# A change to a kernel

A Trainium2 kernel in Tile. Each change is traced through the code before it is run; then its result is given, and at the end why.

## The inputs

From the reference program:

~~~python
D_MODEL = 1024
BATCH = 1
SEQ = 512
DEPTH = 2
HEAD_DIM = 64
HGRN_WIDTH = D_MODEL // 4
HGRN_HEADS = HGRN_WIDTH // HEAD_DIM
HGRN_CHUNK = 64
FOURIER_WIDTH = D_MODEL // 4
FOURIER_GROUPS = FOURIER_WIDTH // HEAD_DIM
ATTN_WIDTH = D_MODEL // 2
ATTN_HEADS = ATTN_WIDTH // HEAD_DIM
MIX_WIDTH = HGRN_WIDTH + FOURIER_WIDTH + ATTN_WIDTH
DILATED_PATTERNS = ((128, 1), (512, 4), (2048, 16))
ROPE_THETA = 10000.0
D_FF = 4 * D_MODEL
RMS_EPS = 1e-6
NEG_BIG = -1e30
IN_SPLITS = (HGRN_WIDTH, HGRN_WIDTH, HGRN_WIDTH, HGRN_WIDTH, HGRN_WIDTH, FOURIER_WIDTH, ATTN_WIDTH, ATTN_WIDTH, ATTN_WIDTH)
IN_WIDTH = sum(IN_SPLITS)
SPLIT_POINTS = [sum(IN_SPLITS[:i + 1]) for i in range(len(IN_SPLITS) - 1)]
kernel_name = "hybrid_hgrn2_fnet_dilated_attn_encoder"
_drawn_inputs = setup_inputs
def setup_inputs(seed: int = 0) -> dict:
    key = jax.random.key(seed)
    ks = jax.random.split(key, 10)
    f32 = jnp.float32
    x = jax.random.normal(ks[0], (BATCH, SEQ, D_MODEL), f32)
    positions = jnp.broadcast_to(jnp.arange(SEQ, dtype=jnp.int32)[None, :], (BATCH, SEQ))
    attn_norm_w = 1.0 + 0.02 * jax.random.normal(ks[1], (DEPTH, D_MODEL), f32)
    w_in = jax.random.normal(ks[2], (DEPTH, D_MODEL, IN_WIDTH), f32) * D_MODEL ** -0.5
    hgrn_lower_bounds = 0.5 * jax.random.normal(ks[3], (DEPTH, 2, HGRN_WIDTH), f32)
    w_out = jax.random.normal(ks[4], (DEPTH, MIX_WIDTH, D_MODEL), f32) * MIX_WIDTH ** -0.5
    mlp_norm_w = 1.0 + 0.02 * jax.random.normal(ks[5], (DEPTH, D_MODEL), f32)
    w_up = jax.random.normal(ks[6], (DEPTH, D_MODEL, D_FF), f32) * D_MODEL ** -0.5
    w_down = jax.random.normal(ks[7], (DEPTH, D_FF, D_MODEL), f32) * D_FF ** -0.5
    final_norm_w = 1.0 + 0.02 * jax.random.normal(ks[8], (D_MODEL,), f32)
    return {"x": x, "positions": positions, "attn_norm_w": attn_norm_w, "w_in": w_in,
            "hgrn_lower_bounds": hgrn_lower_bounds, "w_out": w_out, "mlp_norm_w": mlp_norm_w,
            "w_up": w_up, "w_down": w_down, "final_norm_w": final_norm_w}
def setup_inputs(seed=0):
    import zlib
    import numpy as np
    out = dict(_drawn_inputs(seed))
    spreads = {}
    factors = {'attn_norm_w': 3.82, 'hgrn_lower_bounds': 5.764, 'final_norm_w': 2.994}
    for name, (base, spread) in spreads.items():
        noise = np.random.default_rng([zlib.crc32(name.encode()), seed]).standard_normal(out[name].shape)
        drawn = base * np.exp(spread * noise) if base else spread * noise
        out[name] = __import__('jax').numpy.asarray(drawn.astype(out[name].dtype))
    for name, factor in factors.items():
        out[name] = (out[name] * factor).astype(out[name].dtype)
    return out
~~~

## The kernel

This version passes the check below.

~~~python
import itertools
import math
from contextlib import ExitStack
import numpy as np
import concourse.bacc as bacc
import concourse.bass as bass
import concourse.tile as tile
from concourse import mybir
from concourse.bass_utils import run_bass_kernel_spmd
F32 = mybir.dt.float32
FR = mybir.dt.float32r
I32 = mybir.dt.int32
U8 = mybir.dt.uint8
AF = mybir.ActivationFunctionType
OP = mybir.AluOpType
PSUM = bass.MemoryType.PSUM
DRAM = bass.MemoryType.DRAM
D = 1024
S = 512
DEPTH = 2
DFF = 4096
P = 128
KT = D // P
EPS = 1e-6
NEG = -1e30
MAGIC = 12582912.0
NLEV = 5
COLD = 258
LN = (3.0, 3.5, 8.0)
LH = (8.0, 5.0, 2.0, 3.0, 1.0, 2.5)
LA = (2.5, 3.0, 0.8, 1.6, 0.8)
LM = 2.0
HP = 400
DEEP = 2
START = "ho{}1"
QUANT = 4
BUFS = {"g": 26, "pt": 4, "th": 3, "tq": 3, "ta": 5, "rs": 6, "fss": 4, "ast": 6, "hw": 2,
        "wraw": 3, "wh": 2, "wl": 2, "xh": 1, "xl": 1, "rb": 1, "rr": 1, "pre": 2}
PBUFS = {"mm": 2, "sc": 1, "tr": 2}
ROUND = ("mm", "sc0", "sc1", "mm", "sc2", "sc3")
def _split12(a):
    a = np.asarray(a, np.float64)
    m, e = np.frexp(a)
    h = np.ldexp(np.rint(m * 4096.0), e - 12)
    l = (a - h).astype(np.float32).astype(np.float64)
    m, e = np.frexp(l)
    l = np.ldexp(np.rint(m * 4096.0), e - 12)
    return h.astype(np.float32), l.astype(np.float32)
def _constants():
    c = {}
    cf = np.zeros((P, 132), np.float32)
    cf[:, :128] = np.eye(P)
    cf[:, 128] = 1.0 / D
    cf[:64, 129] = 1.0 / 64
    cf[64:, 130] = 1.0 / 64
    inv = (10000.0 ** (-np.arange(0, 64, 2) / 64)).astype(np.float32)
    cf[:, 131] = np.tile(inv, 4)
    c["c_misc"] = cf
    u = np.arange(896)[None, :] - 384
    p = np.arange(P)[:, None]
    d = np.abs(u - p)
    cnt = (d <= 64).astype(int) + ((d % 4 == 0) & (d <= 256)) + (d % 16 == 0)
    lnc = np.full((P, 896), NEG, np.float32)
    lnc[cnt > 0] = np.log(cnt[cnt > 0].astype(np.float64)).astype(np.float32)
    c["c_lnc"] = lnc
    sel = np.zeros((P, 4, P), np.float32)
    for ch in range(4):
        for f in range(32):
            sel[32 * ch + f, ch, f::32] = 1.0
    c["c_sel"] = sel
    m = np.zeros((P, NLEV, 32), np.float32)
    s = (np.arange(P) % 32)[:, None]
    t = np.arange(32)[None, :]
    for lv in range(NLEV):
        b = 1 << lv
        m[:, lv] = (s // (2 * b) == t // (2 * b)) & (s // b != t // b)
    c["c_mask"] = m
    k = np.arange(64)
    ang = 2 * np.pi * (np.outer(k, k) % 64) / 64
    d1 = np.zeros((P, 2, P))
    for g in range(2):
        d1[64 * g:64 * g + 64, 0, 64 * g:64 * g + 64] = np.cos(ang) / 8.0
        d1[64 * g:64 * g + 64, 1, 64 * g:64 * g + 64] = np.sin(ang) / 8.0
    c["c_d1"] = np.stack(_split12(d1))
    tt = np.arange(S)
    sidx = np.arange(COLD)
    ang = 2 * np.pi * (np.outer(tt, sidx) % S) / S
    c2 = np.stack([np.cos(ang), np.sin(ang)]) / math.sqrt(S)
    c2 = c2.reshape(2, 4, P, COLD).transpose(0, 2, 1, 3)
    h, l = _split12(c2)
    c["c_d2"] = np.ascontiguousarray(np.stack([h[0], l[0], h[1], l[1]]).reshape(4, P, 4 * COLD))
    return c
def _inv2pi_parts():
    num = 159154943091895335768883763372514362034459645740456448747667344058896797634226535
    den = 10 ** len(str(num))
    out, tot = [], 0
    for sh in (14, 12, 12, 12, 12):
        num <<= sh
        q = num // den
        num -= q * den
        tot += sh
        out.append(float(q) * 2.0 ** (-tot))
    return out
class Trunk:
    def __init__(self, ctx, tc, t):
        self.tc, self.nc, self.t = tc, tc.nc, t
        pool = lambda name, bufs, **kw: ctx.enter_context(tc.tile_pool(name=name, bufs=bufs, **kw))
        self.cp = pool("cp", 1)
        self.ps = pool("ps", 1, space=PSUM)
        self.dr = pool("dr", 2, space=DRAM)
        self.clk = 0.0
        self.evt = {}
        self.wlist = self.weight_order()
        self.wnext = []
        self.fresh = []
        self.run()
    def mm(self, out, a, b, **kw):
        n = 1
        for d in out.shape[1:]:
            n *= d
        rate = 2400.0 * (128 // a.shape[0]) if b.dtype == FR else 600.0 * 128.0 / max(32, out.shape[0])
        self.clk += max(n / rate, 0.026)
        self.nc.tensor.matmul(out, a, b, **kw)
    def tp(self, out, a, ident):
        self.clk += 0.107
        self.nc.tensor.transpose(out, a, ident)
    def weave(self, streams):
        live = [[g, 0.0] for g in streams]
        while live:
            while self.fresh:
                live.insert(0, [self.fresh.pop(), 0.0])
            times = [self.evt.get(w, 1e9) if isinstance(w, str) else w for _, w in live]
            i = next((i for i, w in enumerate(times) if w <= self.clk), None)
            if i is None:
                i = min(range(len(live)), key=lambda j: times[j])
                assert times[i] < 1e9, [w for _, w in live]
                self.clk = times[i]
            try:
                live[i][1] = next(live[i][0])
            except StopIteration:
                live.pop(i)
    def psum(self, tag, name):
        if tag[:2] == "sc":
            return self.four[:, int(tag[2]), :]
        return self.ps.tile([P, 512], F32, tag=tag, name=name, bufs=PBUFS[tag])
    def quad(self, name):
        return self.ps.tile([P, 4, 512], F32, tag="sc", name=name, bufs=PBUFS["sc"])
    def buf(self, tag, shape, name, dt=F32):
        return self.cp.tile(shape, dt, tag=tag, name=name, bufs=BUFS[tag])
    def xk(self, k):
        return self.x[k // 2][:, k % 2, :]
    def setup(self):
        nc, cp, t = self.nc, self.cp, self.t
        self.one = cp.tile([P, 1], F32, name="one")
        nc.vector.memset(self.one, 1.0)
        self.preload(AF.Exp, self.one)
        self.nw = cp.tile([P, 2, DEPTH, KT], F32, name="nw")
        nc.gpsimd.dma_start(self.nw, t["nw"])
        lbp = cp.tile([P, DEPTH, 4], F32, name="lbp")
        nc.gpsimd.dma_start(lbp, t["lb"])
        self.lower_bounds(lbp)
        self.new_x("in")
        self.prefetch([lambda: nc.sync.dma_start(self.xk(0), t["x"][:, 0, :]), None])
        for k in range(1, KT):
            nc.sync.dma_start(self.xk(k), t["x"][:, k, :])
        self.misc = cp.tile([P, 132], F32, name="misc")
        nc.sync.dma_start(self.misc, t["c_misc"])
        self.ident = self.misc[:, 0:128]
    def preload(self, func, src):
        nc = self.nc
        self.nc.scalar.activation(self.buf("pre", [P, 1], f"pre{len(self.wlist)}_{func.name}"), src, func)
    def setup_mixers(self):
        nc, cp, t = self.nc, self.cp, self.t
        self.lnc = cp.tile([P, 896], F32, name="lnc")
        self.mask = cp.tile([P, NLEV, 32], U8, name="mask")
        pos_i = self.buf("tq", [P, P], "pos_i", I32)
        for c in range(4):
            nc.gpsimd.dma_start(pos_i[32 * c:32 * c + 32], t["pos"][c:c + 1, :].to_broadcast([32, P]))
        mf = self.buf("tq", [P, NLEV, 32], "mask_f")
        nc.sync.dma_start(mf, t["c_mask"])
        sel = self.buf("g", [P, 4, P], "sel")
        nc.sync.dma_start(sel, t["c_sel"])
        nc.sync.dma_start(self.lnc, t["c_lnc"])
        nc.vector.tensor_copy(self.mask, mf)
        self.fresh.append(self.rope_tables(pos_i, sel))
    def new_x(self, name):
        self.x = [self.buf("g", [P, 2, S], f"x_{name}{i}") for i in range(KT // 2)]
    def lower_bounds(self, lbp):
        nc, cp = self.nc, self.cp
        m = cp.tile([P, 4], F32, name="lbm")
        e = cp.tile([P, DEPTH, 4], F32, name="lbe")
        r = cp.tile([P, 4], F32, name="lbr")
        self.lb = cp.tile([P, DEPTH, 4], F32, name="lbv")
        self.oml = cp.tile([P, DEPTH, 4], F32, name="oml")
        nc.vector.tensor_tensor(m, lbp[:, 0], lbp[:, 1], op=OP.max)
        nc.vector.tensor_tensor(e, lbp, m[:, None, :].to_broadcast([P, DEPTH, 4]), op=OP.subtract)
        nc.scalar.activation(e, e, AF.Exp)
        nc.vector.tensor_tensor(r, e[:, 0], e[:, 1], op=OP.add)
        nc.vector.reciprocal(r, r)
        nc.vector.tensor_tensor(e, e, r[:, None, :].to_broadcast([P, DEPTH, 4]), op=OP.mult)
        nc.vector.tensor_tensor(self.lb[:, 0], e[:, 0], e[:, 0], op=OP.subtract)
        nc.vector.tensor_tensor(self.lb[:, 1], e[:, 0], e[:, 1], op=OP.add)
        nc.vector.tensor_tensor(self.lb[:, 1], self.lb[:, 1], e[:, 0], op=OP.subtract)
        nc.vector.tensor_scalar(self.oml, self.lb, -1.0, 1.0, op0=OP.mult, op1=OP.add)
    def rope_tables(self, pos_i, sel):
        nc, cp = self.nc, self.cp
        v = nc.vector
        tl = self.buf("g", [P, 8, P], "rope_t")
        ang, acc, prod, rnd, a2 = (tl[:, i, :] for i in range(5))
        trig = tl[:, 5:7, :]
        a1 = self.buf("g", [P, P], "rope_a1", FR)
        v.tensor_copy(ang, pos_i)
        v.tensor_scalar(ang, ang, self.misc[:, 131:132], None, op0=OP.mult)
        v.tensor_copy(a1, ang)
        a1 = a1.bitcast(F32)
        v.tensor_tensor(a2, ang, a1, op=OP.subtract)
        c = _inv2pi_parts()
        v.tensor_scalar(acc, a1, c[4], None, op0=OP.mult)
        for a, k in ((a2, 3), (a1, 3), (a2, 2)):
            v.scalar_tensor_tensor(acc, a, c[k], acc, op0=OP.mult, op1=OP.add)
        for a, k in ((a1, 2), (a2, 1), (a1, 1), (a2, 0), (a1, 0)):
            v.tensor_scalar(prod, a, c[k], None, op0=OP.mult)
            v.tensor_scalar(rnd, prod, MAGIC, MAGIC, op0=OP.add, op1=OP.subtract)
            v.tensor_tensor(prod, prod, rnd, op=OP.subtract)
            v.tensor_tensor(acc, acc, prod, op=OP.add)
        rope = self.buf("g", [P, 2, S], "rope")
        self.rope = self.dr.tile([P, 2, S], F32, tag="drope", name="drope", bufs=1)
        for i, off in enumerate((0.25, 0.0)):
            if off:
                v.tensor_scalar(prod, acc, off, None, op0=OP.add)
            else:
                v.tensor_copy(prod, acc)
            for _ in range(2):
                v.tensor_scalar(rnd, prod, MAGIC, MAGIC, op0=OP.add, op1=OP.subtract)
                v.tensor_tensor(prod, prod, rnd, op=OP.subtract)
            tr = trig[:, i, :]
            nc.scalar.activation(tr, prod, AF.Sin, scale=2.0 * math.pi)
        yield "rb00"
        for i in range(2):
            tr = trig[:, i, :]
            ps = self.psum("tr", f"rope_ps{i}")
            for ch in range(4):
                self.mm(ps[:, ch * P:(ch + 1) * P], sel[:, ch, :], tr, start=True, stop=True)
            nc.scalar.activation(rope[:, i, :], ps, AF.Copy)
        nc.scalar.dma_start(self.rope, rope)
        self.evt["rope"] = self.clk
    def weight_order(self):
        w, o = self.t, []
        for l in range(DEPTH):
            for i in (4, 0, 1, 5, 2, 3, 6, 7, 8, 9, 18, 19, 20, 21, 10, 11, 12, 13, 14, 15, 16, 17, 22, 23):
                o.append((w["w_in"][l, i], f"in{l}_{i}"))
            for i in range(2):
                o.append((i, f"fc{l}_{i}"))
            for m in range(KT):
                o.append((w["w_out"][l, m], f"wo{l}_{m}"))
            for hf in range(2):
                for f in range(16):
                    o.append((w["w_up"][l, 16 * hf + f], f"up{l}_{16 * hf + f}"))
                if l < DEPTH - 1:
                    for m in range(KT):
                        for c in range(2):
                            o.append((w["w_dn"][hf, m, c], f"dn{l}_{hf}{m}{c}"))
                else:
                    for q in range(4):
                        for c in range(4):
                            o.append((w["w_dt"][hf, q, c], f"dt{l}_{hf}{q}{c}"))
        return o
    def prefetch(self, after=(None,)):
        nc = self.nc
        if not self.wlist:
            return
        src, name = self.wlist.pop(0)
        h = self.buf("wh", [P, 1032], f"wh_{name}", FR)
        l = self.buf("wl", [P, 1032], f"wl_{name}", FR)
        if isinstance(src, int):
            nc.gpsimd.dma_start(h, self.t["c_d2"][2 * src])
            nc.gpsimd.dma_start(l, self.t["c_d2"][2 * src + 1])
        else:
            raw = self.buf("wraw", [P, 1024], f"wr_{name}")
            n = 1024 // len(after)
            for i, then in enumerate(after):
                cs = slice(i * n, (i + 1) * n)
                nc.sync.dma_start(raw[:, cs], src[:, cs])
                nc.scalar.activation(h[:, cs], raw[:, cs], AF.Copy)
                nc.vector.tensor_tensor(l[:, cs], raw[:, cs], h[:, cs].bitcast(F32), op=OP.subtract)
                if then:
                    then()
        self.wnext.append((name, h, l))
    def weights(self, name, ahead=True):
        if not self.wnext:
            self.prefetch()
        n, h, l = self.wnext.pop(0)
        assert n == name, (n, name)
        if ahead and not self.wnext:
            self.prefetch()
        return h, l
    def mac3(self, out, triples, start, stop, by_tile=False):
        if by_tile:
            for i, tr in enumerate(triples):
                yield from self.mac3(out, [tr], start and i == 0, stop and i == len(triples) - 1)
                yield 0.0
            return
        seq = [(ah, bh) for ah, al, bh, bl in triples]
        seq += [(ah, bl) for ah, al, bh, bl in triples]
        seq += [(al, bh) for ah, al, bh, bl in triples]
        for i, (a, b) in enumerate(seq):
            self.mm(out, a, b, start=start and i == 0, stop=stop and i == len(seq) - 1, skip_group_check=True)
            if i % QUANT == QUANT - 1:
                yield 0.0
    def rsqrt_small(self, ps, n, name):
        nc = self.nc
        v = nc.vector
        m = self.buf("rs", [P, 8], f"m_{name}")[:, :n]
        s = self.buf("rs", [P, 8], f"s_{name}")[:, :n]
        y = self.buf("rs", [P, 8], f"y_{name}")[:, :n]
        v.tensor_scalar(m, ps, EPS, None, op0=OP.add)
        nc.scalar.activation(s, m, AF.Sqrt)
        v.reciprocal(y, s)
        v.tensor_tensor(s, y, y, op=OP.mult)
        v.tensor_tensor(s, s, m, op=OP.mult)
        v.tensor_scalar(s, s, -0.5, 1.5, op0=OP.mult, op1=OP.add)
        v.tensor_tensor(y, y, s, op=OP.mult)
        return y
    def norm_operands(self, which, layer):
        nc = self.nc
        xh = self.buf("xh", [P, KT, S], f"xh{which}{layer}", FR)
        xl = self.buf("xl", [P, KT, S], f"xl{which}{layer}", FR)
        acc = self.buf("th", [P, S], f"nacc{which}{layer}")
        for k in range(KT):
            w = self.nw[:, which, layer, k:k + 1]
            nc.scalar.activation(xh[:, k, :], self.xk(k), AF.Copy, scale=w)
            nc.vector.scalar_tensor_tensor(xl[:, k, :], self.xk(k), w, xh[:, k, :].bitcast(F32),
                                           op0=OP.mult, op1=OP.subtract)
        if which + layer == 0:
            self.prefetch()
        for k in range(KT):
            if k == 0:
                nc.scalar.activation(acc, self.xk(k), AF.Square)
            else:
                sq = self.buf("th", [P, S], f"nsq{which}{layer}{k}")
                nc.scalar.activation(sq, self.xk(k), AF.Square)
                nc.vector.tensor_tensor(acc, acc, sq, op=OP.add)
        self.xh, self.xl = xh, xl
        self.preload(AF.Sqrt, sq[:, 0:1])
        self.acc = acc
    def norm_stats(self, which, layer):
        nc = self.nc
        acc = self.acc
        yield self.clk + (LN[2] if which + layer == 0 else LN[0])
        ps = self.psum("tr", f"nps{which}{layer}")
        for it in range(4):
            self.mm(ps[:, it:it + 1], acc[:, it * P:(it + 1) * P], self.misc[:, 128:129], start=True, stop=True)
        with self.tc.high_priority():
            rcol = self.rsqrt_small(ps[:, 0:4], 4, f"n{which}{layer}")
            if which == 0:
                self.preload(AF.Sigmoid, rcol[:, 0:1])
        yield self.clk + LN[1]
        ps2 = self.psum("tr", f"nbc{which}{layer}")
        for it in range(4):
            self.mm(ps2[:, it * P:(it + 1) * P], rcol[:, it:it + 1].to_broadcast([P, P]), self.ident,
                    start=True, stop=True)
        rb = self.buf("rb", [P, S], f"rb{which}{layer}")
        nc.scalar.activation(rb, ps2, AF.Copy)
        self.rcol, self.rb = rcol, rb
        self.evt[f"rb{which}{layer}"] = self.clk
    def proj_T(self, name, by_tile=False, tag="mm"):
        h, l = self.weights(name)
        ps = self.psum(tag, f"mm_{name}")
        yield from self.mac3(ps, [(h[:, k * P:(k + 1) * P], l[:, k * P:(k + 1) * P], self.xh[:, k, :], self.xl[:, k, :])
                                  for k in range(KT)], True, True, by_tile)
        return ps
    def proj_tok(self, names, name, xh, xl, evac, tags=("mm", "mm")):
        n = len(tags)
        ps = [self.psum(tag, f"mt_{name}{i}") for i, tag in enumerate(tags)]
        reg = [ps[it * n // 4][:, (it * n % 4) // n * 256:(it * n % 4) // n * 256 + 256] for it in range(4)]
        end = len(names) - (2 if n == 4 else 1)
        for c in range(end + 1):
            hl = [self.weights(wn) for wn in (names[c:] if c == end else names[c:c + 1])]
            for it in range(4):
                ss = slice(it * P, (it + 1) * P)
                for i, (h, l) in enumerate(hl):
                    yield from self.mac3(reg[it],
                                         [(xh(4 * (c + i) + k)[:, ss], xl(4 * (c + i) + k)[:, ss], h[:, k * 256:(k + 1) * 256],
                                           l[:, k * 256:(k + 1) * 256]) for k in range(4)],
                                         c + i == 0 and (n == 4 or it % 2 == 0), c + i == len(names) - 1)
                if c == end and n == 4:
                    evac(it, reg[it])
        if n < 4:
            for it in range(4):
                evac(it, reg[it])
    def hgrn_proj(self, layer, p):
        nc = self.nc
        v = nc.vector
        tags = (("mm", "mm", "sc0"), ("sc1", "sc2", "sc3"))[p]
        zq = yield from self.proj_T(f"in{layer}_{4 + p}", p == 0, tags[0])
        zz = []
        self.fresh.append(self.hgrn_gates(layer, p, zq, zz))
        for j in range(2):
            zz.append((yield from self.proj_T(f"in{layer}_{2 * p + j}", False, tags[1 + j])))
        self.evt[f"zp{layer}{p}"] = self.clk
    def hgrn_gates(self, layer, p, zq, zz):
        nc = self.nc
        v = nc.vector
        yield f"rb0{layer}"
        yield f"zp{layer}{p}"
        with self.tc.high_priority(offset=HP):
            qn = self.buf("th", [P, S], f"hqn{layer}{p}")
            v.tensor_tensor(qn, zq, self.rb, op=OP.mult)
            sg = self.buf("th", [P, S], f"hqs{layer}{p}")
            nc.scalar.activation(sg, qn, AF.Sigmoid)
            qq = self.buf("g", [P, 2, S], f"hq_{layer}{p}")
            for j in range(2):
                lo = slice(64 * j, 64 * j + 64)
                ot = slice(64 - 64 * j, 128 - 64 * j)
                v.tensor_tensor(qq[lo, j, :], qn[lo], sg[lo], op=OP.mult)
                nc.gpsimd.dma_start(qq[ot, j, :], qq[lo, j, :])
            q = self.buf("g", [P, 2, S], f"hx{layer}{p}")
            k = self.buf("g", [P, 2, S], f"hy{layer}{p}")
            f = self.buf("g", [P, 2, S], f"hf{layer}{p}")
            for j in range(2):
                h = 2 * p + j
                zs = self.buf("th", [P, S], f"hzs{layer}{h}")
                v.tensor_tensor(zs, zz[j], self.rb, op=OP.mult)
                sp = self.buf("th", [P, S], f"hsp{layer}{h}")
                nc.scalar.activation(sp, zs, AF.Sigmoid)
                nc.scalar.activation(zs, zs, AF.Sigmoid, scale=-1.0)
                om = self.oml[:, layer, h:h + 1]
                v.tensor_scalar(k[:, j, :], zs, om, None, op0=OP.mult)
                nc.scalar.activation(f[:, j, :], sp, AF.Identity, scale=om, bias=self.lb[:, layer, h:h + 1])
                self.late = v.tensor_tensor(q[:, j, :], qq[:, j, :], f[:, j, :], op=OP.mult)
            self.hgrn_pad(0, k)
        self.hg = getattr(self, "hg", {})
        self.hg[p] = (q, k, f, qq)
        self.evt[f"hz{layer}{p}"] = self.clk + LH[0]
    def hgrn_pad(self, lv, k):
        for lo in (0, 64):
            half = lambda z: z[lo:lo + 64].rearrange("p j s -> p (j s)").rearrange("p (n e b) -> p n e b", e=2, b=1 << lv)[:, :, lo // 64, :]
            self.nc.scalar.activation(half(self.kp[lv]), half(k), AF.Copy)
    def hgrn_values(self, layer):
        nc = self.nc
        self.hv = self.buf("g", [P, 4, 256], f"hv{layer}")
        self.gs = self.buf("g", [P, 2, S], f"gs{layer}")
        def ev(it, ps):
            nc.scalar.activation(self.hv[:, it, :], ps, AF.Copy, scale=self.rcol[:, it:it + 1])
        yield from self.proj_tok([f"in{layer}_6", f"in{layer}_7"], f"hi{layer}",
                                 lambda k: self.xh[:, k, :], lambda k: self.xl[:, k, :], ev)
        self.evt[f"hv{layer}"] = self.clk + 1.0
    def hgrn_gate(self, layer, p):
        nc = self.nc
        v = nc.vector
        zg = yield from self.proj_T(f"in{layer}_{8 + p}")
        gn = self.buf("th", [P, S], f"hgn{layer}{p}")
        v.tensor_tensor(gn, zg, self.rb, op=OP.mult)
        sg = self.buf("th", [P, S], f"hgs{layer}{p}")
        nc.scalar.activation(sg, gn, AF.Sigmoid)
        v.tensor_tensor(self.gs[:, p, :], gn, sg, op=OP.mult)
        self.evt[f"hg{layer}{p}"] = self.clk + 1.0
    def hgrn_levels(self, layer, p):
        nc = self.nc
        v, mm = nc.vector, self.mm
        yield f"hz{layer}{p}"
        q, k, f, qq = self.hg[p]
        turns = itertools.cycle((("tr",), ("sc0", "sc1"))[p])
        tot = f.rearrange("p j s -> p (j s)")
        tots = qq.rearrange("p j s -> p (j s)")
        toff = 0
        wt = self.buf("hw", [P, 2, 4, 32], f"hw{layer}{p}")
        def groups(ps, kk, qq):
            for j in range(2):
                for it in range(4):
                    for g in range(4):
                        c0 = it * P + g * 32
                        cc = j * 128 + it * 32
                        mm(ps[32 * g:32 * g + 32, cc:cc + 32], kk[:, j, c0:c0 + 32], qq[:, j, c0:c0 + 32],
                           start=True, stop=True, skip_group_check=True)
        ps = self.psum(next(turns), f"hd{layer}{p}")
        groups(ps, k, qq)
        nc.scalar.activation(wt.rearrange("p a b c -> p (a b c)"), ps[:, 0:256], AF.Copy)
        yield 0.0
        at = f.rearrange("p j (a b) -> p j a b", b=P)
        hb = None
        blk = 1
        for lv in range(7):
            if lv < NLEV:
                ps = self.psum(next(turns), f"hl{layer}{p}{lv}")
                groups(ps, self.kp[lv], q)
            elif blk == 32:
                hb = [self.psum(next(turns), f"hb{layer}{p}{j}") for j in range(2)]
                for j in range(2):
                    for it in range(4):
                        for w in range(2):
                            c0 = it * P + 64 * w
                            cs = slice(c0, c0 + 64)
                            mm(hb[j][64 * w:64 * w + 32, cs], k[0:64, j, c0:c0 + 32], q[0:64, j, cs], start=True, stop=True, skip_group_check=True)
                            mm(hb[j][64 * w + 32:64 * w + 64, cs], k[64:128, j, c0 + 32:c0 + 64], q[64:128, j, cs], start=True, stop=True, skip_group_check=True)
            else:
                for j in range(2):
                    for it in range(4):
                        c0, c1, c2 = it * P, it * P + 64, it * P + 128
                        mm(hb[j][0:64, c1:c2], k[0:64, j, c0:c1], q[0:64, j, c1:c2], start=True, stop=True, skip_group_check=True)
                        mm(hb[j][64:128, c0:c1], k[64:128, j, c1:c2], q[64:128, j, c0:c1], start=True, stop=True, skip_group_check=True)
                for j in range(2):
                    nc.scalar.activation(at[:, j].rearrange("p a b -> p (a b)"), hb[j], AF.Copy)
            nb = S // blk
            te = tot.rearrange("p (n e) -> p n e", e=2)
            if lv > 0:
                new = tots[:, toff:toff + 2 * nb]
                v.tensor_tensor(new, te[:, :, 0], te[:, :, 1], op=OP.mult)
                toff += 2 * nb
                tot = new
                te = tot.rearrange("p (n e) -> p n e", e=2)
            with self.tc.high_priority(offset=HP):
                for z, odd, lo in ((k, 0, 0), (k, 1, 64), (q, 1, 0), (q, 0, 64)):
                    zv = z[lo:lo + 64].rearrange("p j s -> p (j s)").rearrange("p (n e b) -> p n e b", e=2, b=blk)
                    dst = zv[:, :, odd, :]
                    v.tensor_tensor(dst, dst, te[lo:lo + 64, :, 1 - odd, None].to_broadcast([64, nb, blk]), op=OP.mult)
                    if z is k and lo == 64 and lv + 1 < NLEV:
                        self.hgrn_pad(lv + 1, k)
            if lv < NLEV:
                v.copy_predicated(wt.rearrange("p a b c -> p (a b) c"), self.mask[:, lv, None, :].to_broadcast([P, 8, 32]),
                                  ps[:, 0:256].rearrange("p (a c) -> p a c", c=32))
            blk *= 2
            yield self.clk + LH[1]
        af = at.rearrange("p j a b -> p (j a) b")
        for g in range(4):
            gs = slice(32 * g, 32 * g + 32)
            v.tensor_copy(af[gs, :, gs], wt[gs].rearrange("p j a b -> p (j a) b"))
        te = tot.rearrange("p (n e) -> p n e", e=2)
        new = tots[:, toff:toff + 8]
        v.tensor_tensor(new, te[:, :, 0], te[:, :, 1], op=OP.mult)
        new = new.rearrange("p (j a) -> p j a", j=2)
        kt = self.buf("g", [P, 2, 4, P], f"hkt{layer}{p}")
        st = self.buf("ta", [P, 2, 4, 64], f"hst{layer}{p}")
        nc.gpsimd.memset(st[0:64, :, 0, :], 0.0)
        nc.gpsimd.memset(st[64:128, :, 3, :], 0.0)
        for j in range(2):
            ps = self.psum(next(turns), f"hk{layer}{p}{j}")
            for a in range(4):
                self.tp(ps[:, a * P:(a + 1) * P], k[:, j, a * P:(a + 1) * P], self.ident)
            nc.scalar.activation(kt[:, j].rearrange("p a b -> p (a b)"), ps, AF.Copy)
        yield self.clk + LH[2]
        yield f"hv{layer}"
        ps = self.psum(next(turns), f"hs{layer}{p}")
        pss = ps.rearrange("p (j a c) -> p j a c", j=2, a=4)
        for j in range(2):
            h = 2 * p + j
            for a in range(3):
                for dr in range(2):
                    lo = 64 * dr
                    mm(pss[lo:lo + 64, j, a + dr, :], kt[:, j, a + dr, lo:lo + 64], self.hv[:, a + dr, 64 * h:64 * h + 64],
                       start=True, stop=True, skip_group_check=True)
        v.tensor_copy(st[0:64, :, 1, :], pss[0:64, :, 0, :])
        v.tensor_copy(st[64:128, :, 2, :], pss[64:128, :, 3, :])
        for j in range(2):
            for a in (1, 2):
                v.scalar_tensor_tensor(st[0:64, j, a + 1, :], st[0:64, j, a, :], new[0:64, j, a:a + 1], pss[0:64, j, a, :],
                                       op0=OP.mult, op1=OP.add)
                b = 3 - a
                v.scalar_tensor_tensor(st[64:128, j, b - 1, :], st[64:128, j, b, :], new[64:128, j, b:b + 1], pss[64:128, j, b, :],
                                       op0=OP.mult, op1=OP.add)
        yield self.clk + LH[3]
        if p:
            yield f"ho{layer}0"
        po = self.psum(f"sc{2 + p}", f"ho{layer}{p}")
        for it in range(4):
            ss = slice(it * P, (it + 1) * P)
            for j in range(2):
                h = 2 * p + j
                mm(po[64 * j:64 * j + 64, ss], self.hv[:, it, 64 * h:64 * h + 64], at[:, j, it, :],
                   start=it == 0, stop=False, skip_group_check=True)
            for j in range(2):
                mm(po[64 * j:64 * j + 64, ss], st[:, j, it, :], q[:, j, ss], start=False, stop=it == 3, skip_group_check=True)
        sq = self.buf("ta", [P, S], f"hsq{layer}{p}")
        nc.scalar.activation(sq, po, AF.Square)
        yield self.clk + LH[4]
        pn = self.psum(next(turns), f"hn{layer}{p}")
        for it in range(4):
            mm(pn[:, 2 * it:2 * it + 2], sq[:, it * P:(it + 1) * P], self.misc[:, 129:131], start=True, stop=True)
        r = self.rsqrt_small(pn[:, 0:8], 8, f"h{layer}{p}")
        yield self.clk + LH[5]
        yield f"hg{layer}{p}"
        pb = self.psum(next(turns), f"hbc{layer}{p}")
        for it in range(4):
            for j in range(2):
                mm(pb[64 * j:64 * j + 64, it * P:(it + 1) * P], r[:, 2 * it + j:2 * it + j + 1].to_broadcast([P, 64]), self.ident,
                   start=True, stop=True, skip_group_check=True)
        rg = self.buf("ta", [P, S], f"hrg{layer}{p}")
        v.tensor_tensor(rg, self.gs[:, p, :], pb, op=OP.mult)
        og = self.buf("ta", [P, S], f"hog{layer}{p}")
        v.tensor_tensor(og, rg, po, op=OP.mult)
        self.mix_in(layer, p, og)
        self.evt[f"ho{layer}{p}"] = self.clk
    def mix_in(self, layer, k, val):
        m = self.buf("g", [P, 2, S], f"mix{layer}{k}", FR)
        self.nc.scalar.activation(m[:, 0, :], val, AF.Copy)
        self.nc.vector.tensor_tensor(m[:, 1, :], val, m[:, 0, :].bitcast(F32), op=OP.subtract)
        self.mix[k] = m
        self.evt[f"mix{layer}{k}"] = self.clk + LM
    def rope_scale(self, layer):
        nc = self.nc
        self.rr = self.buf("rr", [P, 2, S], f"rr{layer}")
        nc.scalar.dma_start(self.rr, self.rope)
        for i in range(2):
            nc.gpsimd.tensor_tensor(self.rr[:, i, :], self.rr[:, i, :], self.rb, op=OP.mult)
    def attn_qk(self, layer, g, which):
        nc = self.nc
        v = nc.vector
        base = 10 + 4 * g + 2 * which
        cos, sin = self.rr[:, 0, :], self.rr[:, 1, :]
        sc = 0.125 if which == 0 else 1.0
        p1 = yield from self.proj_T(f"in{layer}_{base}")
        r0 = self.buf("tq", [P, S], f"r0{which}{layer}{g}")
        r1 = self.buf("tq", [P, S], f"r1{which}{layer}{g}")
        v.tensor_tensor(r0, p1, cos, op=OP.mult)
        v.tensor_tensor(r1, p1, sin, op=OP.mult)
        p2 = yield from self.proj_T(f"in{layer}_{base + 1}")
        hh = self.buf("g", [P, 2, S], f"qkh{which}{layer}{g}", FR)
        ll = self.buf("g", [P, 2, S], f"qkl{which}{layer}{g}", FR)
        for i, (r, tri, op) in enumerate(((r0, sin, OP.subtract), (r1, cos, OP.add))):
            tb = self.buf("tq", [P, S], f"rb{which}{layer}{g}{i}")
            v.tensor_tensor(tb, p2, tri, op=OP.mult)
            v.tensor_tensor(r, r, tb, op=op)
            nc.scalar.activation(hh[:, i, :], r, AF.Copy, scale=sc)
            v.scalar_tensor_tensor(ll[:, i, :], r, sc, hh[:, i, :].bitcast(F32), op0=OP.mult, op1=OP.subtract)
        return hh, ll
    def attn_proj(self, layer, g):
        q = yield from self.attn_qk(layer, g, 0)
        k = yield from self.attn_qk(layer, g, 1)
        self.qk[g] = q + k
        self.evt[f"qk{layer}{g}"] = self.clk + LA[0]
    def attn_values(self, layer, g):
        nc = self.nc
        va = self.buf("g", [P, 4, 256], f"va{layer}{g}")
        def ev(it, ps):
            nc.scalar.activation(va[:, it, :], ps, AF.Copy, scale=self.rcol[:, it:it + 1])
        yield from self.proj_tok([f"in{layer}_{18 + 2 * g}", f"in{layer}_{19 + 2 * g}"], f"cv{layer}{g}",
                                 lambda k: self.xh[:, k, :], lambda k: self.xl[:, k, :], ev)
        self.va[g] = va
        self.evt[f"va{layer}{g}"] = self.clk + 1.0
    def attn_heads(self, layer):
        nc = self.nc
        v, mm = nc.vector, self.mm
        sets = [(g, it) for g in range(2) for it in range(4)]
        n = len(sets)
        sc_t, ready, pts, mix = {}, {}, {}, {}
        def score(i):
            g, it = sets[i]
            qh, ql, kh, kl = self.qk[g]
            ss = slice(it * P, (it + 1) * P)
            nm = f"{layer}{g}{it}"
            sc4 = self.quad(f"sc{nm}")
            sc = [sc4[:, h, :] for h in range(4)]
            prod = [(a, b, j) for a, b in ((qh, kh), (qh, kl), (ql, kh)) for j in range(2)]
            for r, (a, b, j) in enumerate(prod):
                for h in range(4):
                    lo = slice(32 * h, 32 * h + 32)
                    mm(sc[h], a[lo, j, ss], b[lo, j, :], start=r == 0, stop=r == len(prod) - 1)
            for h in range(4):
                tt = self.buf("ta", [P, S], f"at{nm}{h}")
                st4 = self.buf("ast", [P, 4], f"ast{nm}{h}")
                v.tensor_tensor_reduce(tt, sc[h], self.lnc[:, 384 - it * P:384 - it * P + S], 1.0, -3e38, OP.add, OP.max, st4[:, 0:1])
                v.tensor_scalar(st4[:, 1:2], st4[:, 0:1], -1.0, None, op0=OP.mult)
                nc.scalar.activation(tt, tt, AF.Exp, bias=st4[:, 1:2], accum_out=st4[:, 2:3])
                v.reciprocal(st4[:, 3:4], st4[:, 2:3])
                v.tensor_scalar(tt, tt, st4[:, 3:4], None, op0=OP.mult)
                sc_t[4 * i + h] = tt
                ready[4 * i + h] = self.clk + LA[1] + LA[4] * h
        def turn(j):
            i, h = divmod(j, 4)
            g, it = sets[i]
            pt = pts[j] = self.buf("pt", [P, 4, P], f"pt{layer}{g}{it}{h}")
            tt = sc_t.pop(j)
            tr = self.psum("tr", f"at_tr{layer}{g}{it}{h}")
            for jt in range(4):
                self.tp(tr[:, jt * P:(jt + 1) * P], tt[:, jt * P:(jt + 1) * P], self.ident)
            nc.scalar.activation(pt, tr.rearrange("p (a b) -> p a b", b=P), AF.Copy)
            ready["t", j] = self.clk + LA[2]
        def value(i):
            g, it = sets[i]
            ss = slice(it * P, (it + 1) * P)
            if it == 0:
                mix[g] = [self.buf("g", [P, 2, S], f"mix{layer}{4 + 2 * g + pr}", FR) for pr in range(2)]
            o, va = self.psum("tr", f"ao{layer}{g}{it}"), self.va[g]
            first = True
            for pr in range(2):
                for jt in range(4):
                    for j in range(2):
                        h = 2 * pr + j
                        mm(o[64 * j:64 * j + 64, pr * P:(pr + 1) * P], va[:, jt, 64 * h:64 * h + 64], pts[4 * i + h][:, jt, :],
                           start=pr == 0 and jt == 0, stop=jt == 3, skip_group_check=True)
            for pr in range(2):
                m, ov = mix[g][pr], o[:, pr * P:(pr + 1) * P]
                nc.scalar.activation(m[:, 0, ss], ov, AF.Copy)
                v.tensor_tensor(m[:, 1, ss], ov, m[:, 0, ss].bitcast(F32), op=OP.subtract)
                if it == 3:
                    self.mix[4 + 2 * g + pr] = m
                    self.evt[f"mix{layer}{4 + 2 * g + pr}"] = self.clk + LM
        si = ti = vi = 0
        while vi < n:
            pick = []
            if ti >= 4 * vi + 4:
                pick.append((ready["t", 4 * vi + 3], 2))
            if ti < 4 * si and ti < 4 * vi + BUFS["pt"]:
                pick.append((ready[ti], 1))
            if si < n and 4 * si - ti < BUFS["ta"]:
                g, it = sets[si]
                w = 0.0
                if it == 0:
                    for e in (f"qk{layer}{g}", f"va{layer}{g}", START.format(layer)):
                        yield e
                pick.append((0.0, 0))
            now = [c for w, c in pick if w <= self.clk]
            if not now:
                yield min(w for w, c in pick)
                continue
            c = max(now)
            if c == 2:
                value(vi)
                vi += 1
            elif c == 1:
                turn(ti)
                ti += 1
            else:
                score(si)
                si += 1
            yield 0.0
    def fourier(self, layer):
        nc, t = self.nc, self.t
        v = nc.vector
        us = []
        d1 = self.buf("tq", [P, 2, 256], f"d1{layer}", FR)
        nc.gpsimd.dma_start(d1, t["c_d1"].rearrange("h p a b -> p h (a b)"))
        for p in range(2):
            pu = yield from self.proj_T(f"in{layer}_{22 + p}")
            u = self.buf("g", [P, 2, S], f"fu{layer}{p}", FR)
            nc.scalar.activation(u[:, 0, :], pu, AF.Copy)
            v.tensor_tensor(u[:, 1, :], pu, u[:, 0, :].bitcast(F32), op=OP.subtract)
            us.append(u)
        yield self.clk + 1.5
        ab = []
        for it in range(4):
            ps = self.psum("mm", f"f1{layer}{it}")
            ss = slice(it * P, (it + 1) * P)
            for p in range(2):
                yield from self.mac3(ps[:, p * 256:(p + 1) * 256], [(us[p][:, 0, ss], us[p][:, 1, ss], d1[:, 0, :], d1[:, 1, :])], p == 0, True)
            tm = self.buf("th", [P, S], f"ft{layer}{it}")
            nc.scalar.activation(tm, ps, AF.Copy, scale=self.rcol[:, it:it + 1])
            a = self.buf("g", [P, 2, 2, 256], f"fab{layer}{it}", FR)
            nc.scalar.activation(a[:, 0].rearrange("p a b -> p (a b)"), tm, AF.Copy)
            v.tensor_tensor(a[:, 1].rearrange("p a b -> p (a b)"), tm, a[:, 0].rearrange("p a b -> p (a b)").bitcast(F32), op=OP.subtract)
            ab.append(a)
            yield 0.0
        yield self.clk + 2.5
        pq = [None, None]
        for i in range(2):
            ch, cl = self.weights(f"fc{layer}_{i}")
            for p in range(2):
                ps = self.psum("mm", f"f2{layer}{p}{i}")
                yield from self.mac3(ps[:, 0:COLD], [(ab[it][:, 0, p, i * P:(i + 1) * P], ab[it][:, 1, p, i * P:(i + 1) * P],
                                                     ch[:, it * COLD:(it + 1) * COLD], cl[:, it * COLD:(it + 1) * COLD]) for it in range(4)], True, True)
                if i == 0:
                    cc = self.buf("tq", [P, S], f"fq{layer}{p}")
                    nc.scalar.activation(cc[:, 0:257], ps[:, 0:257], AF.Copy)
                    pq[p] = cc
                else:
                    yy = self.buf("th", [P, S], f"fy{layer}{p}")
                    v.tensor_tensor(yy[:, 0:257], pq[p][:, 0:257], ps[:, 0:257], op=OP.subtract)
                    v.tensor_tensor(yy[:, 511:256:-1], pq[p][:, 1:256], ps[:, 1:256], op=OP.add)
                    self.mix_in(layer, 2 + p, yy)
                    yield self.clk + (1.5 if p == 0 else 0.0)
    def side(self, layer):
        yield f"ho{layer}0"
        yield f"ho{layer}1"
        yield from self.attn_heads(layer)
    def main(self, layer):
        nc = self.nc
        self.mix = [None] * 8
        self.qk, self.va = {}, {}
        self.four = self.quad(f"hgrn{layer}")
        self.kp = [self.buf("g", [P, 2, S], f"kp{layer}{lv}") for lv in range(NLEV)]
        for lv in range(NLEV):
            nc.gpsimd.memset(self.kp[lv], 0.0)
        self.norm_operands(0, layer)
        self.fresh.append(self.norm_stats(0, layer))
        if layer == 0:
            self.setup_mixers()
        yield from self.hgrn_proj(layer, 0)
        yield from self.hgrn_proj(layer, 1)
        yield from self.hgrn_values(layer)
        yield from self.hgrn_gate(layer, 0)
        yield from self.hgrn_gate(layer, 1)
        yield from self.attn_values(layer, 0)
        yield from self.attn_values(layer, 1)
        if layer == 0:
            yield "rope"
        self.rope_scale(layer)
        yield from self.attn_proj(layer, 0)
        yield from self.attn_proj(layer, 1)
        yield from self.fourier(layer)
        yield from self.out_proj(layer)
        yield from self.mlp(layer)
    def out_mac(self, ps, h, l, ks):
        return self.mac3(ps, [(h[:, k * P:(k + 1) * P], l[:, k * P:(k + 1) * P], self.mix[k][:, 0, :], self.mix[k][:, 1, :])
                              for k in ks], 0 in ks, KT - 1 in ks)
    def out_proj(self, layer):
        nc = self.nc
        src = self.t["x"] if layer == 0 else self.spill
        self.new_x(f"a{layer}")
        part = []
        for m in range(KT):
            if m == 0:
                for i in range(2):
                    h, l = self.weights(f"wo{layer}_{i}", i == 0)
                    ps = self.psum("mm", f"mo{layer}{i}")
                    yield from self.out_mac(ps, h, l, (0, 1, 2, 3, 4, 5))
                    part.append((h, l, ps))
                for k in (6, 7):
                    yield f"mix{layer}{k}"
                    yield from self.out_mac(part[0][2], *part[0][:2], (k,))
                self.prefetch()
                ps = part[0][2]
            elif m == 1:
                h, l, ps = part[1]
                yield from self.out_mac(ps, h, l, (6, 7))
            else:
                h, l = self.weights(f"wo{layer}_{m}")
                ps = self.psum("mm", f"mo{layer}{m}")
                yield from self.out_mac(ps, h, l, range(KT))
            xo = self.buf("tq", [P, S], f"xo{layer}{m}")
            nc.sync.dma_start(xo, src[:, m, :])
            nc.vector.tensor_tensor(self.xk(m), xo, ps, op=OP.add)
    def mlp_act(self, layer, f, ps):
        nc = self.nc
        r = self.buf("ta", [P, S], f"mr{layer}{f}")
        nc.vector.scalar_tensor_tensor(r, ps, 0.0, self.rb, op0=OP.max, op1=OP.mult)
        a = self.buf("g", [P, 2, S], f"ma{layer}{f}", FR)
        nc.scalar.activation(r, r, AF.Square)
        nc.scalar.activation(a[:, 0, :], r, AF.Copy)
        nc.vector.tensor_tensor(a[:, 1, :], r, a[:, 0, :].bitcast(F32), op=OP.subtract)
        return a
    def mlp(self, layer):
        nc = self.nc
        last = layer == DEPTH - 1
        self.four = self.quad(f"mlp{layer}")
        self.norm_operands(1, layer)
        self.fresh.append(self.norm_stats(1, layer))
        if last:
            self.xt = [self.buf("g", [P, D], f"xtok{it}") for it in range(4)]
            self.fresh.append(self.x_tok())
        for half in range(2):
            a, ps = [], []
            for f in range(16):
                ps.append((yield from self.proj_T(f"up{layer}_{half * 16 + f}", half == 0 and f == 0, ROUND[f % 6])))
                if half == 0 and f < 3:
                    continue
                yield f"rb1{layer}"
                while ps:
                    a.append(self.mlp_act(layer, half * 16 + len(a), ps.pop(0)))
            if last:
                if half == 0:
                    yield "xtok"
                if half == 1:
                    fw = self.buf("g", [P, D], "fw")
                    nc.sync.dma_start(fw, self.t["fw"].to_broadcast([P, D]))
                    xo = [self.buf("g", [P, D], f"fo{it}") for it in range(4)]
                    ss = [self.buf("fss", [P, 8], f"fss{it}") for it in range(4)]
                for q in range(4):
                    def ev(it, ps, q=q):
                        cs = slice(q * 256, (q + 1) * 256)
                        d = self.xt[it][:, cs]
                        nc.vector.tensor_tensor(d, d, ps, op=OP.add)
                        if half == 1:
                            st = ss[it]
                            o = xo[it][:, cs]
                            nc.scalar.activation(o, d, AF.Square, accum_out=st[:, q:q + 1])
                            if q == 3:
                                with self.tc.high_priority(offset=HP):
                                    r = self.final_scale(it, st)
                            if q < 3:
                                nc.vector.tensor_tensor(o, d, fw[:, cs], op=OP.mult)
                            if 0 < q < 3:
                                nc.vector.tensor_tensor(st[:, q:q + 1], st[:, q:q + 1], st[:, q - 1:q], op=OP.add)
                            if q == 3:
                                nc.scalar.activation(xo[it][:, 0:512], xo[it][:, 0:512], AF.Copy, scale=r)
                                nc.sync.dma_start(self.t["out"][it * P:(it + 1) * P, 0:512], xo[it][:, 0:512])
                                nc.vector.scalar_tensor_tensor(o, d, r, fw[:, cs], op0=OP.mult, op1=OP.mult)
                                nc.vector.tensor_scalar(xo[it][:, 512:768], xo[it][:, 512:768], r, None, op0=OP.mult)
                                nc.sync.dma_start(self.t["out"][it * P:(it + 1) * P, 512:], xo[it][:, 512:])
                    tags = ("mm", "mm", "tr", "sc0") if half == 1 and q == 3 else (("mm", "mm"), ("sc0", "sc1"), ("sc2", "sc3"))[q % 3]
                    yield from self.proj_tok([f"dt{layer}_{half}{q}{c}" for c in range(4)], f"dt{half}{q}",
                                             lambda k: a[k][:, 0, :], lambda k: a[k][:, 1, :], ev, tags)
            else:
                for m in range(KT):
                    ps = self.psum(ROUND[m % 6], f"md{layer}{half}{m}")
                    for c in range(2):
                        h, l = self.weights(f"dn{layer}_{half}{m}{c}")
                        yield from self.mac3(ps, [(h[:, k * P:(k + 1) * P], l[:, k * P:(k + 1) * P], a[8 * c + k][:, 0, :], a[8 * c + k][:, 1, :])
                                                  for k in range(8)], c == 0, c == 1)
                    nc.vector.tensor_tensor(self.xk(m), self.xk(m), ps, op=OP.add)
    def x_tok(self):
        nc = self.nc
        yield self.clk + 20.0
        for it in range(4):
            for hf in range(2):
                ps = self.psum("tr", f"xt{it}{hf}")
                for k in range(4):
                    self.tp(ps[:, k * P:(k + 1) * P], self.xk(4 * hf + k)[:, it * P:(it + 1) * P], self.ident)
                nc.vector.tensor_copy(self.xt[it][:, hf * 512:(hf + 1) * 512], ps)
                yield self.clk + 4.0
        self.evt["xtok"] = self.clk
    def final_scale(self, it, st):
        v = self.nc.vector
        m, s, y, e = (st[:, i:i + 1] for i in (4, 5, 6, 7))
        r = st[:, 0:1]
        v.tensor_tensor(s, st[:, 2:3], st[:, 3:4], op=OP.add)
        v.tensor_scalar(m, s, 1.0 / D, EPS, op0=OP.mult, op1=OP.add)
        self.nc.scalar.activation(s, m, AF.Sqrt)
        v.reciprocal(y, s)
        v.scalar_tensor_tensor(e, y, m, y, op0=OP.mult, op1=OP.mult)
        v.tensor_scalar(e, e, -0.5, 1.5, op0=OP.mult, op1=OP.add)
        v.tensor_tensor(r, y, e, op=OP.mult)
        return r
    def run(self):
        self.setup()
        for layer in range(DEPTH):
            self.weave([self.hgrn_levels(layer, 0), self.hgrn_levels(layer, 1), self.side(layer), self.main(layer)])
            if layer + 1 < DEPTH:
                self.spill = self.dr.tile([P, KT, S], F32, tag="spill", name=f"spill{layer}", bufs=1)
                for k in range(KT // 2):
                    self.nc.gpsimd.dma_start(self.spill[:, 2 * k:2 * k + 2, :], self.x[k])
def _layout(x, positions, attn_norm_w, w_in, hgrn_lower_bounds, w_out, mlp_norm_w, w_up, w_down, final_norm_w):
    a = {}
    cc = np.ascontiguousarray
    a["x"] = cc(np.asarray(x).reshape(S, KT, P).transpose(2, 1, 0))
    a["pos"] = cc(np.asarray(positions).reshape(4, P))
    nw = np.stack([np.asarray(attn_norm_w), np.asarray(mlp_norm_w)])
    a["nw"] = cc(nw.reshape(2, DEPTH, KT, P).transpose(3, 0, 1, 2))
    a["fw"] = cc(np.asarray(final_norm_w).reshape(1, D))
    lb = np.asarray(hgrn_lower_bounds).reshape(DEPTH, 2, 4, 64)
    a["lb"] = cc(lb.transpose(1, 3, 0, 2).reshape(P, DEPTH, 4))
    def chunk_T(w, cols):
        k = w.shape[0] // P
        return w[:, cols].reshape(k, P, len(cols)).transpose(1, 0, 2).reshape(P, -1)
    def chunk_tok(w, cols, k0):
        return chunk_T(w[k0 * P:(k0 + 4) * P], cols)
    w_in = np.asarray(w_in)
    r = np.arange
    aq, ai, azf, azb, ag, bu, cq, ck, cv = 0, 256, 512, 768, 1024, 1280, 1536, 2048, 2560
    out = np.empty((DEPTH, 24, P, 1024), np.float32)
    for l in range(DEPTH):
        w = w_in[l]
        ch = []
        for h in range(4):
            ch.append(chunk_T(w, np.concatenate([azf + 64 * h + r(64), azb + 64 * h + r(64)])))
        for p in range(2):
            ch.append(chunk_T(w, aq + P * p + r(P)))
        for c in range(2):
            ch.append(chunk_tok(w, ai + r(256), 4 * c))
        for p in range(2):
            ch.append(chunk_T(w, ag + P * p + r(P)))
        for g in range(2):
            for b in (cq, ck):
                for hf in range(2):
                    cols = np.concatenate([b + 64 * (4 * g + h) + 32 * hf + r(32) for h in range(4)])
                    ch.append(chunk_T(w, cols))
        for g in range(2):
            for c in range(2):
                ch.append(chunk_tok(w, cv + 256 * g + r(256), 4 * c))
        for p in range(2):
            ch.append(chunk_T(w, bu + P * p + r(P)))
        for i, c in enumerate(ch):
            out[l, i] = c
    a["w_in"] = out
    w_out = np.asarray(w_out)
    a["w_out"] = cc(w_out.reshape(DEPTH, KT, P, KT, P).transpose(0, 3, 2, 1, 4).reshape(DEPTH, KT, P, 1024))
    w_up = np.asarray(w_up)
    a["w_up"] = cc(w_up.reshape(DEPTH, KT, P, 32, P).transpose(0, 3, 2, 1, 4).reshape(DEPTH, 32, P, 1024))
    w_down = np.asarray(w_down)
    a["w_dn"] = cc(w_down[0].reshape(2, 2, 8, P, KT, P).transpose(0, 4, 1, 3, 2, 5).reshape(2, KT, 2, P, 1024))
    a["w_dt"] = cc(w_down[1].reshape(2, 4, 4, P, 4, 256).transpose(0, 4, 1, 3, 2, 5).reshape(2, 4, 4, P, 1024))
    a.update(_constants())
    return a
def build(arrays):
    nc = bacc.Bacc("TRN2", target_bir_lowering=False, num_devices=1)
    t = {}
    for name, a in arrays.items():
        t[name] = nc.dram_tensor(f"in_{name}", a.shape, mybir.dt.from_np(a.dtype), kind="ExternalInput").ap()
    t["out"] = nc.dram_tensor("out_0", (S, D), F32, kind="ExternalOutput").ap()
    with tile.TileContext(nc, schedule_with_timeline_sim=True) as tc:
        with ExitStack() as ctx:
            with tc.manual_schedule(engines={mybir.EngineType.PE}):
                Trunk(ctx, tc, t)
    return nc
def kernel(**inputs):
    arrays = _layout(**inputs)
    nc = build(arrays)
    r = run_bass_kernel_spmd(nc, [{f"in_{k}": v for k, v in arrays.items()}], core_ids=[0])
    return np.asarray(r.results[0]["out_0"]).reshape(1, S, D)
~~~

## The check

Each version is built for the chip and then run in the instruction-level simulator with its race detector on. The run must end, and the outputs must be finite and agree with the reference within bounds. A version can fail by a data race, a semaphore race, a deadlock, NaN or inf, wrong values, a read of memory that it has not written, or a refusal by the build. The simulator fills memory that was never written with NaN and refuses most reads of bytes that still belong to an earlier tile. Tile gives a tile its slot at its first write; tiles of one tag take their slots in the order in which the code first writes them, while other ready work may be reordered; a deadlock over slots is found when the kernel is built.

## Change 1, to the kernel above

~~~diff
--- before.py
+++ after.py
@@ -988,7 +988,7 @@
     t["out"] = nc.dram_tensor("out_0", (S, D), F32, kind="ExternalOutput").ap()
     with tile.TileContext(nc, schedule_with_timeline_sim=True) as tc:
         with ExitStack() as ctx:
-            with tc.manual_schedule(engines={mybir.EngineType.PE}):
+            with tc.manual_schedule(engines={mybir.EngineType.PE, mybir.EngineType.DVE, mybir.EngineType.Pool, mybir.EngineType.SP}):
                 Trunk(ctx, tc, t)
     return nc
 def kernel(**inputs):
~~~

### Trace

1. There is one hunk, in `build`. `tc.manual_schedule(engines={mybir.EngineType.PE})` becomes a set that also holds DVE, Pool and SP. No shape, tag, slot count, PSUM bank or index changes. What changes is that VectorE, GpSimd and SP instructions keep code order. ScalarE stays free.

2. Data dependences: every read in the code follows its write in the code. A fixed code order cannot invert such an edge, and Tile still places the semaphores. Values and races are therefore not touched. What remains is slots: a first write early in an in-order queue can wait for a release that comes later in the code. The tags are taken in turn.

3. Weights, `wh`/`wl` 2 and `wraw` 3. `weights` pops n, then `prefetch` writes n+1 before the matmuls of n. The DVE subtract into `l` of n+1 needs the slot of n-1, whose matmuls are earlier in PE order. First trip: two free slots. Middle and last trips: the same distance of two. SP's raw DMA waits only for readers already coded. This closes.

4. `tq` 3: in `attn_qk`, r0, r1 and one tb are live. The second tb follows `v.tensor_tensor(r, r, tb, op=op)`, the first tb's last read. `th` 3: `acc` plus two `sq`; the gate functions hold at most two and have no yield between allocation and last use. `rs` 6: rcol, a kept y and three more make 5.

5. `g` 26. MLP of layer 1, second half: xt 4, a 16, fw 1, xo 4 = 25, with x released by `x_tok`, because `yield "xtok"` in half 0 comes first. HGRN before attention: kp 5, two times four, hv, gs and va 2 give 17, and the first qk 4 gives 21. The kp tiles end at level 4, before kt and most of qk. The attention and Fourier phase: va 2, qk 8, mix 8, fu 2, fab 4 = 24. The new x tiles start after the mixes are complete. By this estimate no write needs a later release.

6. `ta` 5 is different. `score` is allowed when `4 * si - ti < BUFS["ta"]`, so with 4 outstanding it writes 4 more: 8 against 5 slots. In score(1) the h=0 tile takes slot five; h=1, 2, 3 need turns 0, 1, 2, which come later in the code. DVE now stands still at `tensor_tensor_reduce` for h=1. Does PE reach turn(0) without any later DVE instruction?

7. First window. `score` costs 24 × 512/9600 = 1.28; turn(0) is ready 1.6 after score(0), so main gets roughly a chunk of four matmuls there and another before turn(2). Eight matmuls of a 24-matmul projection cross at most one weight boundary, and that weight was split one projection earlier. Its `mm` bank was evacuated by DVE code before the window. PE proceeds; turn(0) reads tt0, finished by DVE earlier; h=1 gets its slot, and so on.

8. Middle trip: score(2) comes at ti=4, before value(0). Tiles 9, 10, 11 need turns 4, 5, 6, and `ti < 4 * vi + BUFS["pt"]` puts value(0) before turn 4. value(0) takes one `tr` slot, released by the DVE subtract into `m[:, 1, ss]`, which stands behind the stalled writes. Turns 4, 5 and 6 then have the other `tr` slot, evacuated by `nc.scalar.activation(pt, ...)` on the free ScalarE. Since slots come from a free pool, one slot is enough; strict rotation would have hung at turn 5. The pt slots are freed by value(0)'s matmuls on PE. No second value lies inside the window.

9. Is main inside that window? In steady state turns are ready (about 6.4 after their score against 4.0) and value is ready after 1.28 against 0.8, and side stands ahead of main in `weave`. So no main matmul is expected there.

10. Set 4 waits for `qk{layer}1`. Then si=4 and ti=12, so tiles 13 to 15 already have turns 8 to 10; DVE is unblocked and main can finish. Last trip, score(7): turns 24 to 26 follow value(5) alike. The single `sc` quad needs only the previous score's DVE reads, complete by then.

11. Pool: kp memsets, qq copies, `c_d2` loads, `rr` products and spills wait only on earlier code. `rr` and `rb` with one slot are rewritten after their last coded reader.

12. Forecast: a pass, probably slower. The riskiest access is score's h=1 write with 8 tiles over 5 `ta` slots; the ScalarE evacuation in `turn` lets PE free them. The remaining risk is a deadlock there.

Verdict before the run: it passes the check (chance of passing: 75 in 100).

### Result

The version passed the check.

## Why change 1 passed

A near version deadlocked:

~~~text
DeadlockException: Deadlock detected!
Tile wr_in0_23_2350 (needed by I-2351, InstDMACopy from kernel.py::283) is waiting for a slot of tag 'wraw' of pool 'cp' (bufs=3); all of that tag's slots are held by wr_in0_16_2014, wr_in0_17_2270, wr_in0_22_2305.
Tile at_tr0002_2002 (needed by I-2003, InstMatmult from kernel.py::126) is waiting for a slot of tag 'tr' of pool 'ps' (bufs=2); all of that tag's slots are held by at_tr0000_1988, at_tr0001_1995.
Tile at0013_1968 (needed by I-1970, InstCustomDveAnt from kernel.py::661) is waiting for a slot of tag 'ta' of pool 'cp' (bufs=5); all of that tag's slots are held by at0002_1908, at0003_1915, at0010_1947, at0011_1954, at0012_1961.
[cut]
~~~

From that version to this one:

~~~diff
--- before.py
+++ after.py
@@ -989,5 +989,5 @@
     with tile.TileContext(nc, schedule_with_timeline_sim=True) as tc:
         with ExitStack() as ctx:
-            with tc.manual_schedule(engines={mybir.EngineType.PE, mybir.EngineType.Activation, mybir.EngineType.DVE}):
+            with tc.manual_schedule(engines={mybir.EngineType.PE, mybir.EngineType.DVE, mybir.EngineType.Pool, mybir.EngineType.SP}):
                 Trunk(ctx, tc, t)
     return nc
~~~

The riskiest place is `score(1)`. The guard `4 * si - ti < BUFS["ta"]` admits it at si=1, ti=0, because 4 < 5. It then writes four more `ta` tiles beside four live ones, so 8 tiles share 5 slots. With DVE in code order, the writes for h=1, 2 and 3 wait for the transposes of turns 0, 1 and 2, which come later in the code.

Those turns share two `tr` slots. The line that keeps them moving is `nc.scalar.activation(pt, tr.rearrange("p (a b) -> p a b", b=P), AF.Copy)`, on an engine the new set leaves free.

The near version's set also held `mybir.EngineType.Activation`. Its message shows `at0013` waiting on holders that include `at0002`, while `at_tr0002` waits on `at_tr0000` and `at_tr0001`. The copies that release those two stand behind `at0013`'s Exp in ScalarE order, and that Exp needs the DVE write that has no slot. The cycle closes there. `wr_in0_23` is likely a consequence: the splits of earlier raw weights sit in the same stuck queues.

The rule, from code and message: an in-order engine must not wait for a slot whose release needs a later instruction of an in-order engine behind the same wait. Leaving ScalarE out removes that link. Ordering Pool and SP adds no such wait that the passing run met.

On a chip. No chip run of this version is shown, and a pass in the simulator leaves that open.

The trace in hindsight. Steps 6 to 8 decided it and name the real cause.

Step 7 is false in "turn(0) is ready 1.6 after score(0)": `LA[1]` is 3.0, so 1.72 remains after score(1). It is also false in "a chunk of four matmuls there and another before turn(2)". Chunks cost 0.853, so two end at 1.71, just short of it, and a third starts: 12 matmuls, and none falls between turns 0 and 2. The ids agree: twelve numbers lie between I-1970's group of five and the `pt` tile before `at_tr0000_1988`, and the `at_tr` ids are 7 apart.

Step 9's "against 4.0" should be 3.0 for the first turn of a set, rising by `LA[4]` to 5.4 for h=3; its 6.4, to the first turn, is right. Neither changes the conclusion.

Step 8 leaned on free-pool slot choice; the pass settles that turns 4 to 6 get through. Step 5's totals were estimates, and the pass closes them. "probably slower" is not run.

To carry over. When engines are added to a fixed-order set, find each tag written ahead of its release in code order, and check that the chain releasing it, here the `tr` evacuation in `turn`, runs on an engine not stuck behind that write.
